# Two transformer layers with attention mixers, gated FFNs and RMS norms

A Trainium2 kernel in raw Bass, and a series of changes to it. Each change is traced through the code, then its result is given.

The sync engine streams weight units into four `w_raw` buffers. ScalarE rounds almost every unit into `w_hi` (the last ones go into `h_hi`), VectorE subtracts to get the remainder `w_lo`, and PE forms each product with these weight units from three matmuls of high and low parts. In the two mixers ScalarE, VectorE and PE walk the same step lists, `SEQ0` and `SEQ1`, and each FFN is a software pipeline of up-projection, convolution, GELU, product and down-projection. For each RMS norm VectorE adds squares into `ssq`, PE sums them over partitions, and `ssq_added` counts one clearing and eight additions (nine for the last norm, whose last block is added in halves). All order between engines comes from explicit semaphore counts, and buffers such as `sq` (also `diag`) and the PSUM banks are reused under them.

## The inputs

The reference program's inputs, by name, type and shape:

~~~text
x: float32 [1, 512, 1024]
norm_mix: float32 [2, 1024]
norm_ffn: float32 [2, 1024]
norm_final: float32 [1024]
ab_w_in: float32 [1, 1024, 3088]
ab_w_gate2: float32 [1, 16, 256]
ab_b_gate: float32 [1, 256]
ab_gla_norm: float32 [1, 512]
ab_w_out: float32 [1, 1024, 1024]
c_w_qkv: float32 [1, 1024, 1536]
c_sinks: float32 [1, 16]
c_w_out: float32 [1, 1024, 1024]
rel_bias: float32 [32, 16]
ffn_w_up: float32 [2, 1024, 5632]
ffn_conv_w: float32 [2, 3, 5632]
ffn_conv_b: float32 [2, 5632]
ffn_w_down: float32 [2, 2816, 1024]
~~~

## The kernel

This version passes the check below. Parts that the changes do not touch are left out, as marked.

~~~python
from contextlib import ExitStack
import numpy as np
import concourse.bass as bass
from concourse import mybir
F32 = mybir.dt.float32
F32R = mybir.dt.float32r
BF16 = mybir.dt.bfloat16
ACT = mybir.ActivationFunctionType
ALU = mybir.AluOpType
AX = mybir.AxisListType
P = 128
T = 512
D = 1024
KC = D // P
TT = T // P
LAYERS = 2
CHUNK = 64
NCH = T // CHUNK
GH, GK, GV = 4, 64, 128
RANK = 16
TAU = 16.0
SH, SD = 8, 64
CH, CKV, CD = 16, 4, 64
DFF = 2816
FC = DFF // P
EPS = 1e-6
NEG = -1e30
RAW = 4
SPL = 2
UC = KC * P
# ... lines 31 to 33 left out
KG = GH * GK + RANK
# ... lines 35 to 37 left out
UP = 2 * FC
DRAIN = 3
DN = (6, 6, 5, 5)
DOFF = (0, 6, 12, 17)
# ... lines 42 to 48 left out
U_END = U_DN1 + 4 * KC
def parts_of(units):
    return [("unit", u, (q, q + 1)) for u in units for q in range(8)]
# ... lines 52 to 59 left out
def merged(fill, events):
    seq, at = [], 0
    for n, name, i in events:
        seq += fill[at:n] + [(name, i, None)]
        at = n
    return joined(seq + fill[at:])
def out_parts(c, blocks):
    return [("out", c, (k,)) for k in blocks]
# ... lines 68 to 84 left out
def mix0_order():
    q, k = parts_of([0]), parts_of([1])
    fill = q[:4] + k[:4] + q[4:] + k[4:] + parts_of(range(2, N0))
    fill += out_parts(0, (4, 5, 6)) + out_parts(1, (4, 5, 6)) + out_parts(0, (7,)) + out_parts(1, (7,))
    return merged(fill + out_parts(0, range(4)) + out_parts(1, range(4)), EVENTS0)
EVENTS1 = ((2, "split", 2), (6, "ssq", 0), (10, "rinv", 0), (10, "split", 3), (21, "split", 4), (26, "s", 0),
           (26, "split", 5), (28, "s_exp", 0), (32, "s", 1), (33, "split", 6), (33, "split", 7), (36, "s_norm", 0),
           (45, "s_exp", 1), (50, "split", 8), (51, "s", 2), (51, "s_norm", 1), (53, "s_exp", 2), (53, "t", 0),
           (58, "s_norm", 2), (58, "split", 9), (61, "s", 3), (61, "t", 1), (68, "s", 4), (70, "s_exp", 3),
           (70, "t", 2), (70, "s_exp", 4), (70, "s_norm", 3), (71, "split", 10), (76, "s_norm", 4),
           (77, "split", 11), (78, "t", 3), (79, "split", 12), (80, "s", 5), (83, "t", 4), (83, "s_exp", 5),
           (88, "o", 0), (89, "o", 1), (92, "split", 13), (92, "o", 2), (92, "s_norm", 5), (93, "o", 3),
           (96, "o", 4), (96, "t", 5), (96, "s", 6), (97, "o", 5), (98, "s", 7), (104, "split", 14),
           (105, "s_norm", 6), (105, "s_exp", 6), (106, "s_norm", 7), (106, "s_exp", 7), (107, "t", 6),
           (109, "t", 7), (110, "o", 6), (111, "o", 7))
def mix1_order():
    fill = parts_of(range(N1))
    for c in range(3):
        fill += out_parts(c, range(6))
    return merged(fill + [step for c in range(3) for step in out_parts(c, (6, 7))], EVENTS1)
SEQ0, SEQ1 = mix0_order(), mix1_order()
SPL1 = 3
THIRD0, THIRD1 = 2, 3
U_TWO = 20
def slot(u):
    if u < U_TWO:
        return (0, 1, THIRD0)[u % 3]
    return (U_MIX1 % 2, (U_MIX1 + 1) % 2, THIRD1)[(u - U_MIX1) % 3] if U_MIX1 <= u < U_UP1 else u % SPL
def slot_free(u):
    last = [k for k in range(u) if slot(k) == slot(u)]
    return max(last[-1] + 1 if last else 0, U_UP0 if slot(u) == THIRD1 else 0)
S_GAIN = 0
S_GLA = S_GAIN + 5 * KC
S_CONV = S_GLA + GH
S_SINK = S_CONV + LAYERS * UP * 4
S_END = S_SINK + CH // 2
ZOFF = (0, 512, 1024, 896)
ZW = (512, 384, 256, 128)
ZN = 1280
def trunk(nc, xT, w_mix0, w_mix1, w_up, w_down, small, wg2, bias, out):
    ctx = ExitStack()
    with ctx:
        def sb(name, shape, dt=F32, where=ctx):
            return where.enter_context(nc.sbuf_tensor(name, shape, dt))
        def sem(name):
            return ctx.enter_context(nc.semaphore(name))
# ... lines 131 to 134 left out
        eps_col = sb("eps_col", [P, 1])
        gelu_warm = sb("gelu_warm", [P, 1])
        sb("filler", [P, 32])
        x = sb("x", [P, KC, T])
        h_hi = sb("h_hi", [P, KC, T], F32R)
        h_lo = sb("h_lo", [P, KC, T], F32R)
        w_raw = [sb(f"w_raw{r}", [P, UC]) for r in range(RAW)]
        w_hi = [sb(f"w_hi{s}", [P, UC], F32R) for s in range(SPL)]
        w_lo = [sb(f"w_lo{s}", [P, UC], F32R) for s in range(SPL)]
        rinv = sb("rinv", [P, T])
        ssq = sb("ssq", [P, T])
        sq = sb("sq", [P, T])
        ident = sb("ident", [P, P])
        ones = sb("ones", [P, P])
        diag = sq
        m0 = ExitStack()
        def s0(name, shape, dt=F32):
            return sb(name, shape, dt, m0)
        ident_bf = s0("ident_bf", [P, P], BF16)
        negmask = s0("negmask", [P, P], BF16)
        negtri = s0("negtri", [P, P], F32R)
        negones = s0("negones", [P, P], F32R)
        tri_f = s0("tri_f", [P, P])
        tri16 = s0("tri16", [P, P])
        early = ExitStack()
        w_hi.append(sb("w_hi_early", [P, UC], F32R, early))
        w_lo.append(sb("w_lo_early", [P, UC], F32R, early))
        early.close()
        raT = s0("raT", [P, GH, T])
        qbT = s0("qbT", [P, SH // 2, T])
        kbT = s0("kbT", [P, SH // 2, T])
# ... lines 166 to 189 left out
        def s1(name, shape, dt=F32):
            return sb(name, shape, dt, m1)
# ... lines 192 to 216 left out
        ps = ctx.enter_context(nc.psum_tensor("ps", [P, 8, T], F32))
        zs = ps[:, 4:7, :].rearrange("p b t -> p (b t)")
        B_O = 7
        B_RES = 4
        B_G = 2
        B_Z = 4
        g_banks = ps[:, B_G:B_G + 2, :].rearrange("p b t -> p (b t)")
        B_SSQ, B_RINV = 6, 7
        B_SC, B_T, B_PV = 2, 4, 6
# ... lines 226 to 234 left out
        consts = sem("consts")
        consts_dve = sem("consts_dve")
        sq_ready = sem("sq_ready")
        ssq_added = sem("ssq_added")
        hi_ready = sem("hi_ready")
        lo_ready = sem("lo_ready")
        x_updated = sem("x_updated")
        ssq_col = sem("ssq_col")
        var_ready = sem("var_ready")
        rcol_ready = sem("rcol_ready")
        diag_ready = sem("diag_ready")
        rbc_done = sem("rbc_done")
        rinv_ready = sem("rinv_ready")
        a_taken = sem("a_taken")
        b_taken = sem("b_taken")
        sb_z = sem("sb_z")
        sb_abs = sem("sb_abs")
        sb_e = sem("sb_e")
        sb_ln = sem("sb_ln")
        sb_sp = sem("sb_sp")
        sb_hi = sem("sb_hi")
        sb_lo = sem("sb_lo")
        sb_sum = sem("sb_sum")
        sb_w = sem("sb_w")
        sb_pv = sem("sb_pv")
        oc_hi_ready = sem("oc_hi_ready")
        oc_lo_ready = sem("oc_lo_ready")
        silu_done = sem("silu_done")
        g_t = sem("g_t")
        g_tcopy = sem("g_tcopy")
        g_z = sem("g_z")
# ... lines 266 to 315 left out
        def gain_at(n, c):
            return par[:, bass.ds(S_GAIN + n * KC + c, 1)]
        def blk(t, c):
            return t[:, bass.ds(c, 1), :].rearrange("p o t -> p (o t)")
        B_PARTS = {"vb": 4, "va": 4, "kg": 3, "v": 2}
        B_COLS = {"vb": SH * SD, "va": GH * GV, "kg": KG, "v": CKV * CD}
        def a_before(units, u):
            return sum(n not in B_PARTS for n, _ in units[:u])
        def a_bank0(a):
            return B_Z + a if a < 2 else a % 2
        def a_bank1(a):
            return a % 2 + (B_T if a in (2, 3) else 0)
        def out_bank(c, units):
            if units is MIX1 and c in (2, 3):
                return B_SC + c - 2
            return (a_before(units, len(units)) + c) % 2 if c < 2 else B_RES + c % 2
        def b_tile(tt, n_cols):
            return ps[:, tt, 0:n_cols]
        def v_tile(tt, n_cols):
            return ps[:, B_PV + tt // 2, (tt % 2) * n_cols:(tt % 2 + 1) * n_cols]
        def b_before(units, u):
            return TT * sum(n in B_PARTS and i == B_PARTS[n] - 1 for n, i in units[:u])
        def b_order(a):
            return (a % 2, 1 - a % 2, 2, 3)
        A_MIX0, B_MIX0 = a_before(MIX0, N0), b_before(MIX0, N0)
        N_CONSTS = 16
        WARM = 14
        NADD = KC + 1
        TH = T // 2
        def tok_half(half):
            return slice(half * TH, half * TH + TH)
        def last_w(t, k):
            return t[:, :, :].rearrange("p c t -> p (c t)")[:, DOFF[k] * P:(DOFF[k] + DN[k]) * P]
        B_LAST = (0, 1)
        B_RBC = (7, 4)
        SSQ_AT, RBC_AT, EARLY = 5, 14, 5
        def x_pair(i):
            return xT[:, 2 * i * T:(2 * i + 2) * T].rearrange("p (c t) -> p c t", t=T)
        def o1_psum(b):
            return ps[:, B_PV + b, :].rearrange("p (c e q) -> p e c q", e=2, q=CHUNK)
        def by_head(t):
            return t.rearrange("p (h c) -> p h c", h=2)
        def o1_half(t, g, b):
            return t[:, 2 * g:2 * g + 2, b * T // 2:(b + 1) * T // 2].rearrange("p e (c q) -> p e c q", q=CHUNK)
        block = ctx.enter_context(nc.Block())
        @block.sync
        def _(sp):
            def unit(u, r, src, cols=UC):
                sp.wait_ge(w_lo_ready, u - (RAW - 1))
                sp.dma_start(w_raw[r][:, 0:cols], src).then_inc(w_loaded[r], 16)
            def one(t, i):
                return t[bass.ds(i, 1)].rearrange("o p c -> (o p) c")
            for u in range(RAW):
                sp.dma_start(w_raw[u][:, :], w_mix0[u]).then_inc(w_loaded[u], 16)
                if u < 2:
                    i = 3 * u
                    sp.dma_start(x[:, 2 * i:2 * i + 2, :], x_pair(i)).then_inc(x_loaded[i], 16)
            sp.dma_start(wg2_sb[:, :], wg2).then_inc(wg2_loaded, 16)
            with sp.Fori(1, U_UP0 // RAW) as i:
                for k in range(RAW):
                    unit(RAW * i + k, k, one(w_mix0, RAW * i + k))
            for u in range(U_UP0 // RAW * RAW, U_UP0):
                unit(u, u % RAW, w_mix0[u])
            def ffn(layer, u_up, u_dn):
                with sp.Fori(0, UP // RAW) as i:
                    for k in range(RAW):
                        unit(u_up + k + RAW * i, (u_up + k) % RAW, one(w_up, layer * UP + k + RAW * i))
                with sp.Fori(0, KC) as i:
                    for k in range(len(DN)):
                        src = w_down[bass.ds(layer * KC + i, 1), :, DOFF[k] * P:(DOFF[k] + DN[k]) * P]
                        unit(u_dn + k + RAW * i, (u_dn + k) % RAW,
                             src.rearrange("o p c -> (o p) c"), DN[k] * P)
            ffn(0, U_UP0, U_DN0)
            with sp.Fori(0, (N1 + KC) // RAW) as i:
                for k in range(RAW):
                    unit(U_MIX1 + k + RAW * i, (U_MIX1 + k) % RAW, one(w_mix1, k + RAW * i))
            ffn(1, U_UP1, U_DN1)
            for half in range(2):
                for c in range(0, KC, 2):
                    sp.wait_ge(out_ready, KC * half + c + 2)
                    dst = out[:, c * T:(c + 2) * T].rearrange("p (c t) -> p c t", t=T)[:, :, tok_half(half)]
                    sp.dma_start(dst, x[:, c:c + 2, tok_half(half)]).then_inc(out_written, 16)
            sp.wait_ge(out_written, 16 * KC)
        @block.gpsimd
        def _(pool):
            n = [0]
            def step(ins):
                ins.then_inc(consts, 1)
                n[0] += 1
                pool.wait_ge(consts, n[0])
# ... lines 406 to 430 left out
            for half in range(2):
                cols = slice(2 * half, 2 * half + 2)
                pool.wait_ge(var_ready, 2 * LAYERS + half + 1)
                g.tensor_tensor(rinv_col[:, cols], var_col[:, cols], mhalf[:, cols], ALU.pow).then_inc(rcol_ready, 1)
        @block.scalar
        def _(act):
            s = nc.scalar
            def hi(u, gen, r, cols=UC):
                act.wait_ge(w_loaded[r], 16 * gen + 16)
                act.wait_ge(unit_done, u - (SPL - 1))
                s.activation(w_hi[r % SPL][:, 0:cols], w_raw[r][:, 0:cols], ACT.Copy).then_inc(w_hi_ready, 1)
            def hi_static(u):
                r, n = u % RAW, slot(u)
                act.wait_ge(w_loaded[r], 16 * (u // RAW) + 16)
                act.wait_ge(unit_done, slot_free(u))
                s.activation(w_hi[n][:, 0:UC], w_raw[r][:, :], ACT.Copy).then_inc(w_hi_ready, 1)
            def norm_tile(norm, c, r, last=False):
                act.wait_ge(x_updated, r + 1)
                act.wait_ge(ssq_added, norm * NADD + 1 + c)
                if not last:
                    s.activation(blk(h_hi, c), blk(x, c), ACT.Copy, scale=gain_at(norm, c)).then_inc(hi_ready, 1)
                s.activation(sq[:, :], blk(x, c), ACT.Square).then_inc(sq_ready, 1)
            def rinv_copy(norm):
                act.wait_ge(rbc_done, norm + 1)
                s.activation(rinv[:, :], ps[:, B_RINV, :], ACT.Copy).then_inc(rinv_ready, 1)
            act.dma_start(par[:, :], small).then_inc(par_loaded, 16)
            for i in (1, 2):
                act.dma_start(x[:, 2 * i:2 * i + 2, :], x_pair(i)).then_inc(x_loaded[i], 16)
            for c in range(KC):
                if c % 4 == 0:
                    act.wait_ge(w_loaded[c // 4], 16)
                    s.activation(w_hi[c // 4][:, :], w_raw[c // 4][:, :], ACT.Copy).then_inc(w_hi_ready, 1)
                if c == 0:
                    act.wait_ge(par_loaded, 16)
                if c % 2 == 0:
                    act.wait_ge(x_loaded[c // 2], 16)
                s.activation(h_hi[:, c, :], x[:, c, :], ACT.Copy, scale=gain_at(0, c)).then_inc(hi_ready, 1)
            def b_evac(dst, n_cols, src, tiles):
                for tt in tiles:
                    s.activation(dst[:, tt, :], src(tt, n_cols), ACT.Copy,
                                 scale=rinv_col[:, tt:tt + 1]).then_inc(b_taken, 1)
            for name, i, span in SEQ0:
                if name == "unit":
                    n, part = MIX0[i]
                    if n in B_PARTS and part == B_PARTS[n] - 1:
                        dst, order = {"vb": vb, "va": va, "kg": kg}[n], b_order(a_before(MIX0, i))
                        if span[0] < 4 <= span[1]:
                            act.wait_ge(b_half, b_before(MIX0, i + 1) // TT)
                            b_evac(dst, B_COLS[n], b_tile, order[0:2])
                        if span[1] == 8:
                            act.wait_ge(unit_done, i + 1)
                            b_evac(dst, B_COLS[n], b_tile, order[2:4])
                elif name == "split":
                    hi_static(i)
                elif name == "sq":
                    for c in range(4 * i, 4 * i + 4):
                        s.activation(sq0[c], x[:, c, :], ACT.Square).then_inc(sq_ready, 1)
                elif name == "rinv":
                    rinv_copy(0)
                elif name == "z":
                    act.wait_ge(sb_z, i + 1)
                    act.wait_ge(sb_sp, i)
                    s.activation(sbE[:, :], zs[:, 0:ZN], ACT.Abs).then_inc(sb_abs, 1)
                elif name == "z_exp":
                    act.wait_ge(sb_abs, i + 1)
                    s.activation(sbE[:, :], sbE[:, :], ACT.Exp, scale=-1.0).then_inc(sb_e, 1)
                elif name == "z_ln":
                    act.wait_ge(sb_e, i + 1)
                    s.activation(sbE[:, :], sbE[:, :], ACT.Ln, bias=1.0).then_inc(sb_ln, 1)
                elif name == "sfx":
                    act.wait_ge(sb_sum, i + 1)
                    act.wait_ge(sb_pv, i // 2)
                    s.activation((sbS if i % 2 else sbW)[:, :], zs[:, 0:ZN], ACT.Exp).then_inc(sb_w, 1)
                elif name == "pv":
                    act.wait_ge(sb_pv, i + 1)
                    s.activation(oc_hi[:, GH + i, :], ps[:, B_O, :], ACT.Copy).then_inc(oc_hi_ready, 1)
                elif name == "gz":
                    act.wait_ge(g_z, 1)
# ... lines 509 to 519 left out
                elif name == "go":
                    act.wait_ge(g_o, i + 1)
                    s.activation(oF[:, 2 * i:2 * i + 2, :].rearrange("p a t -> p (a t)"), g_banks, ACT.Copy).then_inc(g_ocopy, 1)
                elif name == "gn":
                    act.wait_ge(g_osum, i + 1)
# ... lines 525 to 529 left out
                elif name == "silu":
                    act.wait_ge(a_taken, a_before(MIX0, MIX0.index(("ra", 2 * i + 1))) + 1)
                    s.activation(raT[:, 2 * i:2 * i + 2, :], raT[:, 2 * i:2 * i + 2, :], ACT.Silu).then_inc(silu_done, 1)
                elif name == "gout":
                    for h in (2 * i, 2 * i + 1):
                        act.wait_ge(g_out, h + 1)
                        s.activation(oc_hi[:, h, :], oF[:, h, :], ACT.Copy).then_inc(gla_hi_ready, 1)
            def w_out(norm, u0, r0, ahead):
                for c in range(KC):
                    if c + ahead < KC + SPL:
                        hi_static(u0 + c + ahead)
                    norm_tile(norm, c, r0 + c)
            def ffn(layer, norm, u_up, u_dn, r0, next_cols, last):
                act.wait_ge(warmed, layer)
                s.activation(gelu_warm[:, :], par[:, 0:1], ACT.Gelu_apprx_tanh).then_inc(warmed, 1)
                def up_hi(i, k, cols=UC):
                    hi(u_up + k + SPL + 4 * i, (u_up + k + SPL) // RAW + i, (u_up + k + SPL) % RAW, cols)
                def mid(i, k):
                    m, pair = layer * UP + k + 4 * i, layer * FC + k // 2 + 2 * i
                    taps = S_CONV + (layer * UP + k) * 4 + 16 * i
                    if k >= 4 or not isinstance(i, int) or pair >= 2:
                        act.wait_ge(ylo_ready if k % 2 else y_mul, pair - 1)
                    act.wait_ge(u_scaled, m + 1)
                    s.activation(cv[k % 4][:, :], us[k % 2][:, 2:2 + T], ACT.Identity,
                                 bias=par[:, bass.ds(taps + 3, 1)],
                                 scale=par[:, bass.ds(taps + 2, 1)]).then_inc(u_mid, 1)
                def gelu(i, k):
                    act.wait_ge(conv2, layer * UP + k + 4 * i + 1)
                    s.activation(cv[k % 4][:, :], cv[k % 4][:, :], ACT.Gelu_apprx_tanh).then_inc(gelu_done, 1)
                def y_hi_part(i, k):
                    act.wait_ge(y_mul, layer * FC + k // 2 + 2 * i + 1)
                    s.activation(blk(y_hi, k // 2 + 2 * i), cv[(k + 1) % 4][:, :], ACT.Copy).then_inc(yhi_ready, 1)
                def later_stages(i, k):
                    static = isinstance(i, int)
                    if k % 2 == 0 and not (static and 4 * i + k < 2) and not (static and 4 * i + k > UP):
                        gelu(i, k - 2)
                    if k % 2 == 0 and not (static and 4 * i + k < 4):
                        y_hi_part(i, k - 4)
# ... lines 568 to 585 left out
                def down_hi(i, kk, cols):
                    hi(u_dn + kk + SPL + 8 * i, (u_dn + kk + SPL) // RAW + 2 * i, (u_dn + kk + SPL) % RAW, cols)
# ... lines 588 to 591 left out
                def last_hi(k):
                    u = u_dn + 4 * (KC - 1) + k
                    act.wait_ge(w_loaded[u % RAW], 16 * (u // RAW) + 16)
                    act.wait_ge(unit_done, u_dn)
                    s.activation(last_w(h_hi, k), w_raw[u % RAW][:, 0:DN[k] * P], ACT.Copy).then_inc(w_hi_ready, 1)
                def last_squares():
                    for half in range(2):
                        act.wait_ge(x_updated, r0 + KC + half)
                        act.wait_ge(ssq_added, (norm + 1) * NADD + KC)
                        s.activation(sq[:, tok_half(half)], x[:, KC - 1, tok_half(half)],
                                     ACT.Square).then_inc(sq_ready, 1)
# ... lines 603 to 619 left out
            for name, i, span in SEQ1:
# ... lines 621 to 647 left out
                elif name == "t":
                    act.wait_ge(c_t, i + 1)
                    s.activation(prTs[i][:, :, :].rearrange("p c k -> p (c k)"),
                                 ps[:, B_T:B_T + 2, :].rearrange("p b t -> p (b t)"), ACT.Copy).then_inc(c_tc, 1)
                elif name == "o":
                    act.wait_ge(c_pv, i + 1)
                    s.activation(o1_half(o1_hi, i // 2, i % 2), o1_psum(i % 2), ACT.Copy).then_inc(o1_hi_ready, 1)
            w_out(3, U_OUT1, 2 * KC, SPL1)
            ffn(1, 3, U_UP1, U_DN1, 3 * KC, None, True)
        @block.vector
        def _(dve):
            v = nc.vector
            def lo(u, r, cols=UC):
                dve.wait_ge(w_hi_ready, u + 1)
                v.tensor_tensor(w_lo[r % SPL][:, 0:cols], w_raw[r][:, 0:cols],
                                w_hi[r % SPL][:, 0:cols].bitcast(F32), ALU.subtract).then_inc(w_lo_ready, 1)
            def lo_static(u):
                dve.wait_ge(w_hi_ready, u + 1)
                v.tensor_tensor(w_lo[slot(u)][:, 0:UC], w_raw[u % RAW][:, :], w_hi[slot(u)][:, 0:UC].bitcast(F32),
                                ALU.subtract).then_inc(w_lo_ready, 1)
            def add_sq(norm, c, squares=sq[:, :]):
                dve.wait_ge(sq_ready, norm * KC + 1 + c)
                dve.wait_ge(ssq_added, norm * NADD + 1 + c)
                v.tensor_tensor(ssq[:, :], ssq[:, :], squares, ALU.add).then_inc(ssq_added, 1)
            def h_lo_part(norm, c):
                dve.wait_ge(hi_ready, norm * KC + 1 + c)
                v.scalar_tensor_tensor(blk(h_lo, c), blk(x, c), gain_at(norm, c),
                                       blk(h_hi, c).bitcast(F32), ALU.mult, ALU.subtract).then_inc(lo_ready, 1)
            def res_add(c, bank, units):
                dve.wait_ge(unit_done, units)
                v.tensor_tensor(blk(x, c), ps[:, bank, :], blk(x, c), ALU.add).then_inc(x_updated, 1)
            def res_split(norm, c, r, last=False):
                if not last:
                    dve.wait_ge(x_updated, r + 1)
                    h_lo_part(norm, c)
                add_sq(norm, c)
            def rms(norm):
                dve.wait_ge(ssq_col, norm + 1)
                v.tensor_scalar(var_col[:, :], ps[:, B_SSQ, 0:TT], 1.0 / D, EPS, ALU.mult, ALU.add).then_inc(var_ready, 1)
                if norm < 2 * LAYERS:
                    v.memset(ssq[:, :], 0.0).then_inc(ssq_added, 1)
                dve.wait_ge(rcol_ready, norm + 1)
                v.tensor_tensor(diag[:, :].rearrange("p (a t) -> p a t", a=TT),
                                ident[:, :].unsqueeze(1).broadcast_to([P, TT, P]),
                                rinv_col[:, :].unsqueeze(2).broadcast_to([P, TT, P]), ALU.mult).then_inc(diag_ready, 1)
            v.memset(ssq[:, :], 0.0).then_inc(ssq_added, 1)
            for c in range(KC):
                if c % 4 == 0:
                    lo_static(c // 4)
                h_lo_part(0, c)
            dve.wait_ge(consts, N_CONSTS)
            v.tensor_copy(ident_bf[:, :], ident[:, :]).then_inc(consts_dve, 1)
            v.tensor_copy(negtri[:, :], tri_f[:, :]).then_inc(consts_dve, 1)
            v.tensor_scalar(negones[:, :], ones[:, :], -1.0, None, ALU.mult).then_inc(consts_dve, 1)
            def a_evac0(u):
# ... lines 703 to 708 left out
                else:
                    dst, width = (qbT, SD) if n == "qb" else (qaT, GK)
                    ins = v.scalar_tensor_tensor(dst[:, i, :], src, width ** -0.5, rinv[:, :], ALU.mult, ALU.mult)
                ins.then_inc(a_taken, 1)
            for name, i, span in SEQ0:
                if name == "unit" and span[1] == 8:
# ... lines 715 to 720 left out
                        add_sq(0, c, sq0[c])
                elif name == "ssq":
                    rms(0)
                elif name == "rinv":
                    dve.wait_ge(rinv_ready, 1)
                    a_evac0(0)
                    a_evac0(1)
                elif name == "z_soft":
                    dve.wait_ge(sb_ln, i + 1)
                    dve.wait_ge(sb_pv, i // 2)
                    v.scalar_tensor_tensor(sbS[:, :], zs[:, 0:ZN], 0.0, sbE[:, :], ALU.max, ALU.add).then_inc(sb_sp, 1)
                    dve.wait_ge(sb_sp, i + 1)
                    v.tensor_copy(sbH[:, :], sbS[:, :]).then_inc(sb_hi, 1)
                    dve.wait_ge(sb_hi, i + 1)
                    v.tensor_tensor(sbL[:, :], sbS[:, :], sbH[:, :].bitcast(F32), ALU.subtract).then_inc(sb_lo, 1)
                elif name == "pv":
                    dve.wait_ge(oc_hi_ready, i + 1)
                    v.tensor_tensor(oc_lo[:, GH + i, :], ps[:, B_O, :],
                                    oc_hi[:, GH + i, :].bitcast(F32), ALU.subtract).then_inc(oc_lo_ready, 1)
                elif name == "gz":
                    dve.wait_ge(g_t, 1)
                    v.tensor_copy(gaT[0:RANK, :], ps[0:RANK, B_G, :]).then_inc(g_tcopy, 1)
                elif name == "gz_v":
                    dve.wait_ge(g_ln, 1)
                    v.scalar_tensor_tensor(gL[:, :], g_banks, 0.0, gE[:, :], ALU.min, ALU.subtract).then_inc(g_log, 1)
                elif name == "gd_v":
                    dve.wait_ge(g_exp, 1)
                    keys = kg[:, :, 0:GH * GK]
                    v.tensor_tensor(keys, gE[:, :].rearrange("p (a n) -> p a n", a=TT), keys, ALU.mult).then_inc(g_kd, 1)
                elif name == "gkv_v":
                    dve.wait_ge(g_kv, i + 1)
# ... lines 752 to 778 left out
            def w_out(norm, u0, r0, units, ahead):
                for c in range(KC):
                    res_add(c, out_bank(c, units), u0 + c + 1)
                    if c + ahead < KC + SPL:
                        lo_static(u0 + c + ahead)
                    res_split(norm, c, r0 + c)
            def ffn(layer, norm, u_up, u_dn, r0, next_cols, last):
                def up_lo(i, k, cols=UC):
                    lo(u_up + k + SPL + 4 * i, (u_up + k + SPL) % RAW, cols)
                def up_scale(i, k):
                    dve.wait_ge(unit_done, u_up + k + 1 + 4 * i)
                    if not isinstance(i, int) or 4 * i + k >= 2:
                        dve.wait_ge(conv2, layer * UP + k - 1 + 4 * i)
                    v.tensor_tensor(us[k % 2][:, 2:2 + T], ps[:, k, :], rinv[:, :], ALU.mult).then_inc(u_scaled, 1)
# ... lines 793 to 801 left out
                def y_product(i, k):
                    dve.wait_ge(conv2, layer * UP + k + 4 * i + 2)
                    dve.wait_ge(gelu_done, layer * FC + k // 2 + 2 * i + 1)
                    v.tensor_tensor(cv[(k + 1) % 4][:, :], cv[(k + 1) % 4][:, :], cv[k % 4][:, :],
                                    ALU.mult).then_inc(y_mul, 1)
                def y_lo_part(i, k):
                    dve.wait_ge(yhi_ready, layer * FC + k // 2 + 2 * i + 1)
                    p = k // 2 + 2 * i
                    v.tensor_tensor(blk(y_lo, p), cv[(k + 1) % 4][:, :], blk(y_hi, p).bitcast(F32),
                                    ALU.subtract).then_inc(ylo_ready, 1)
# ... lines 812 to 842 left out
                def down_lo(i, kk, cols):
                    lo(u_dn + kk + SPL + 8 * i, (u_dn + kk + SPL) % RAW, cols)
# ... lines 845 to 848 left out
                def last_lo(k):
                    u = u_dn + 4 * (KC - 1) + k
                    dve.wait_ge(w_hi_ready, u + 1)
                    v.tensor_tensor(last_w(h_lo, k), w_raw[u % RAW][:, 0:DN[k] * P],
                                    last_w(h_hi, k).bitcast(F32), ALU.subtract).then_inc(w_lo_ready, 1)
# ... lines 854 to 938 left out
            def last_scale(half, c0, c1):
                dve.wait_ge(rbc_done, 2 * LAYERS + half + 1)
                for c in range(c0, c1):
                    v.scalar_tensor_tensor(x[:, c, tok_half(half)], x[:, c, tok_half(half)], gain_at(2 * LAYERS, c),
                                           ps[:, B_RBC[half], 0:TH], ALU.mult, ALU.mult).then_inc(out_ready, 1)
# ... lines 944 to 963 left out
        def _(pe):
            mm = nc.tensor.matmul
            def three(dst, w, m, first, last, shared=False):
                mm(dst, w[0], m[0], start=first, stop=False, skip_group_check=shared)
                mm(dst, w[0], m[1], start=False, stop=False, skip_group_check=shared)
                return mm(dst, w[1], m[0], start=False, stop=last, skip_group_check=shared)
            def w_blocks(s, c, n=P):
                return tuple(t[s][:, c * n:(c + 1) * n] for t in (w_hi, w_lo))
# ... lines 972 to 981 left out
            def b_unit(u, part, parts, tile, n_cols, span=(0, 8), a_taken_by=None):
# ... lines 983 to 987 left out
                for step in range(span[0] * steps // 8, span[1] * steps // 8):
# ... lines 989 to 991 left out
                    if a_taken_by is not None and c == 0 and tt == 1:
                        pe.wait_ge(a_taken, a_taken_by)
                    tok = slice(tt * P, (tt + 1) * P)
                    ins = three(tile(tt, n_cols), (h_hi[:, c, tok], h_lo[:, c, tok]), w_blocks(slot(u), k, n_cols),
# ... lines 996 to 1000 left out
            def ssq_mm(norm):
                if norm == 0:
                    pe.wait_ge(consts, N_CONSTS)
                pe.wait_ge(ssq_added, NADD * (norm + 1))
                for tt in range(TT):
                    ins = mm(ps[:, B_SSQ, tt:tt + 1], ssq[:, tt * P:(tt + 1) * P], ones[:, 0:1],
                             start=True, stop=True)
                ins.then_inc(ssq_col, 1)
            def rinv_mm(norm):
                pe.wait_ge(diag_ready, norm + 1)
                mm(ps[:, B_RINV, :], ones[:, :], diag[:, :], start=True, stop=True).then_inc(rbc_done, 1)
            def out_blocks(units, u0, c, blocks, first, last, o_hi, o_lo, ready):
                if first:
# ... lines 1014 to 1020 left out
            def out_tiles(units, u0, r0, o_hi, o_lo):
                for c in range(3 if units is MIX1 else 2, KC):
                    if c >= (6 if units is MIX1 else 4):
                        pe.wait_ge(x_updated, r0 + c - 1)
                    out_blocks(units, u0, c, range(KC), True, True, o_hi, o_lo, lambda k: None)
            def is_first(seq, at):
                return all(step[:2] != seq[at][:2] for step in seq[:at])
            def is_last(seq, at):
                return all(step[:2] != seq[at][:2] for step in seq[at + 1:])
            def ffn(layer, norm, u_up, u_dn, r0, last):
                def up(i, k):
                    pe.wait_ge(u_scaled, layer * UP + k - 3 + 4 * i)
                    a_unit(u_up + k + 4 * i, (u_up + k) % SPL, k)
                a_unit(u_up, slot(u_up), 0, norm * KC)
                ssq_mm(norm)
                a_unit(u_up + 1, slot(u_up + 1), 1)
                rinv_mm(norm)
                a_unit(u_up + 2, slot(u_up + 2), 2)
                a_unit(u_up + 3, slot(u_up + 3), 3)
                with pe.Fori(1, UP // 4) as i:
                    for k in range(4):
                        up(i, k)
                def down_pair(i, first):
                    for j in range(2):
                        if not (first and r0 == 0):
                            pe.wait_ge(x_updated, r0 + j - 1 + 2 * i)
                        for k in range(4):
                            kk = u_dn + 4 * j + k
                            pe.wait_ge(w_lo_ready, kk + 1 + 8 * i)
                            if first and j == 0:
                                pe.wait_ge(ylo_ready, layer * FC + DOFF[k] + DN[k])
                            for b in range(DN[k]):
                                c = DOFF[k] + b
                                ins = three(ps[:, B_RES + j, :], w_blocks(kk % SPL, b),
                                            (y_hi[:, c, :], y_lo[:, c, :]), c == 0, c == FC - 1)
                            ins.then_inc(unit_done, 1)
                down_pair(0, True)
                with pe.Fori(1, KC // 2 - (1 if last else 0)) as i:
                    down_pair(i, False)
                if last:
                    down_tail(u_dn, r0)
            def down_tail(u_dn, r0):
                pe.wait_ge(x_updated, r0 + KC - 3)
                for k in range(4):
# ... lines 1065 to 1070 left out
                    ins.then_inc(unit_done, 1)
                pe.wait_ge(u_scaled, LAYERS * UP)
                for half in range(2):
                    toks = tok_half(half)
# ... lines 1075 to 1089 left out
            def last_sum(half):
                pe.wait_ge(ssq_added, NADD * 2 * LAYERS + KC + half + 1)
                for tt in (2 * half, 2 * half + 1):
                    ins = mm(ps[:, B_SSQ, tt:tt + 1], ssq[:, tt * P:(tt + 1) * P], ones[:, 0:1], start=True, stop=True)
                ins.then_inc(ssq_col, 1)
            def last_rbc(half):
                pe.wait_ge(diag_ready, 2 * LAYERS + half + 1)
                mm(ps[:, B_RBC[half], 0:TH], ones[:, :], diag[:, tok_half(half)],
                   start=True, stop=True).then_inc(rbc_done, 1)
            pe.wait_ge(consts, 3)
            for _ in range(WARM):
                mm(ps[:, B_RINV, 0:P], ones[:, :], ones[:, :], start=True, stop=True)
            for at, (name, i, span) in enumerate(SEQ0):
                if name == "unit":
# ... lines 1104 to 1113 left out
                    else:
                        if a >= 4 and span[0] == 0:
                            pe.wait_ge(a_taken, a - 1)
                        if b_done and span[0] == 0:
                            after_group = MIX0[i - 1][0] in B_PARTS
                            pe.wait_ge(b_taken, b_done - TT + 1 if after_group else b_done)
                        a_unit(i, slot(i), a_bank0(a), 0 if i < 2 else None, span)
                elif name == "ssq":
                    ssq_mm(0)
                elif name == "rinv":
                    rinv_mm(0)
                elif name == "z":
                    j, rows = i // 2, slice(SD * (i % 2), SD * (i % 2) + SD)
                    pe.wait_ge(a_taken, a_before(MIX0, MIX0.index(("kb", j))) + 1)
                    pe.wait_ge(consts_dve, 3)
                    pe.wait_ge(sb_w, i)
                    for b in (0, 1, 3, 2):
                        mm(zs[:, ZOFF[b]:ZOFF[b] + ZW[b]], kbT[rows, j, b * P:(b + 1) * P],
                           qbT[rows, j, b * P:T], start=b != 3, stop=False, skip_group_check=True)
                    for b in range(TT):
                        ins = mm(zs[:, ZOFF[b]:ZOFF[b] + P], ident_bf[:, :], negmask[:, :],
                                 start=False, stop=False, skip_group_check=True)
                    ins.then_inc(sb_z, 1)
                elif name == "sfx":
                    pe.wait_ge(sb_lo, i + 1)
                    for b in range(TT):
                        for c in range(b, TT):
                            lhs = negtri if c == b else negones
                            dst = zs[:, ZOFF[b] + (c - b) * P:ZOFF[b] + ZW[b]]
                            for part in (sbH, sbL):
                                ins = mm(dst, lhs[:, :], part[:, ZOFF[c]:ZOFF[c] + ZW[c]],
                                         start=False, stop=c == TT - 1 and part is sbL, skip_group_check=True)
                    ins.then_inc(sb_sum, 1)
                elif name == "pv":
# ... lines 1148 to 1155 left out
                elif name == "gt":
                    pe.wait_ge(b_taken, b_before(MIX0, MIX0.index(("kg", 2)) + 1))
                    for tt in range(TT):
                        ins = nc.tensor.transpose(ps[0:RANK, B_G, tt * P:(tt + 1) * P], kg[:, tt, GH * GK:KG],
# ... lines 1160 to 1194 left out
                elif name == "go":
                    pe.wait_ge(a_taken, a_before(MIX0, MIX0.index(("qa", 1))) + 1)
                    pe.wait_ge(g_state, 2 * NCH)
                    if i:
# ... lines 1199 to 1213 left out
                elif name == "out":
                    if is_first(SEQ0, at):
                        pe.wait_ge(a_taken, A_MIX0 - 1 + i)
                    def ready(k):
                        pe.wait_ge(*((gla_lo_ready, k + 1) if k < GH else (oc_lo_ready, k - GH + 1)))
                    out_blocks(MIX0, U_OUT0, i, span, is_first(SEQ0, at), is_last(SEQ0, at), oc_hi, oc_lo, ready)
            out_tiles(MIX0, U_OUT0, 0, oc_hi, oc_lo)
            ffn(0, 1, U_UP0, U_DN0, KC, False)
            for at, (name, i, span) in enumerate(SEQ1):
                if name == "unit":
# ... lines 1224 to 1227 left out
                    else:
                        if a >= 4 and span[0] == 0:
                            pe.wait_ge(a_taken, A_MIX0 + a - 1)
                        a_unit(U_MIX1 + i, slot(U_MIX1 + i), a_bank1(a), 2 * KC if i == 0 else None, span)
                elif name == "ssq":
# ... lines 1233 to 1235 left out
                elif name == "s":
                    g, half = i // 2, i % 2
                    for unit in (("k", g // 2), ("q", 2 * g + 1)):
                        pe.wait_ge(a_taken, A_MIX0 + a_before(MIX1, MIX1.index(unit)) + 1)
                    pe.wait_ge(c_pad, 1)
                    pe.wait_ge(c_bias, i)
# ... lines 1242 to 1248 left out
                elif name == "t":
                    if i == 0:
                        pe.wait_ge(a_taken, A_MIX0 + 4)
                    pe.wait_ge(c_p, i + 1)
                    pe.wait_ge(c_tc, i)
# ... lines 1254 to 1274 left out
                elif name == "out":
                    if is_first(SEQ1, at):
                        if i < 2:
                            pe.wait_ge(a_taken, A_MIX0 + a_before(MIX1, N1) - 1 + i)
                        else:
                            pe.wait_ge(c_bias, CH // 2)
                    def ready(k):
                        pe.wait_ge(o1_lo_ready, 2 * (k // 2) + 2)
# ... lines 1283 to 1285 left out
def t5_bucket(rel):
    buckets, far = 32, 128
    nb = buckets // 2
    exact = nb // 2
    n = np.abs(rel)
    large = exact + (np.log(np.maximum(n, 1) / exact) / np.log(far / exact) * (nb - exact)).astype(np.int32)
    return (np.where(rel > 0, nb, 0) + np.where(n < exact, n, np.minimum(large, nb - 1))).astype(np.int32)
def stationary(w):
    k, n = w.shape
    return w.reshape(k // P, P, n // P, P).transpose(2, 1, 0, 3).reshape(n // P, P, k)
def moving(w):
    k, n = w.shape
    per = UC // n
    parts = -(-k // (P * per))
    w = np.concatenate([w, np.zeros((parts * per * P - k, n), w.dtype)])
    units = w.reshape(parts, per, P, n).transpose(0, 2, 1, 3).reshape(parts, P, per * n)
    return np.concatenate([units, np.zeros((parts, P, UC - per * n), w.dtype)], axis=2)
def columns(a):
    a = np.asarray(a)
    return np.moveaxis(a.reshape(*a.shape[:-1], a.shape[-1] // P, P), -1, 0).reshape(P, -1)
def kernel(x, norm_mix, norm_ffn, norm_final, ab_w_in, ab_w_gate2, ab_b_gate, ab_gla_norm, ab_w_out,
# ... lines 1307 to 1345 left out
    aps = {n: nc.dram_tensor(n, a.shape, F32, kind="ExternalInput").ap() for n, a in arrays.items()}
    out = nc.dram_tensor("out", (P, KC * T), F32, kind="ExternalOutput").ap()
# ... lines 1348 to 1350 left out
def columns_of_tokens(a):
    return a.T.reshape(KC, P, T).transpose(1, 0, 2).reshape(P, KC * T)
~~~

## The check

Each version is built for the chip and then run in the instruction-level simulator with its race detector on. The run must end, and the outputs must be finite and agree with the reference within bounds. A version can fail by a data race (a PSUM bank conflict among them), a semaphore race, a deadlock, NaN or inf, wrong values, a read of memory that it has not written, or a refusal by the build. The simulator fills memory that was never written with NaN and refuses most reads of bytes that still belong to an earlier tile.

## Change 1, to the kernel above

~~~diff
--- before.py
+++ after.py
@@ -103,6 +103,11 @@
         fill += out_parts(c, range(6))
     return merged(fill + [step for c in range(3) for step in out_parts(c, (6, 7))], EVENTS1)
 SEQ0, SEQ1 = mix0_order(), mix1_order()
+def swap_before(j):
+    steps = [(name, i) for name, i, _ in SEQ0]
+    before = steps[:steps.index(("z", 2 * j - 1))] if j else []
+    running = max([i for name, i in before if name == "unit"], default=0)
+    return max(running, MIX0.index(("kb", j))) + RAW + 1
 SPL1 = 3
 THIRD0, THIRD1 = 2, 3
 U_TWO = 20
@@ -147,6 +152,8 @@
         ident = sb("ident", [P, P])
         ones = sb("ones", [P, P])
         diag = sq
+        q_swap, k_swap = sq, ssq
+        FIRST_SWAPPED = 1
         m0 = ExitStack()
         def s0(name, shape, dt=F32):
             return sb(name, shape, dt, m0)
@@ -247,6 +254,7 @@
         rinv_ready = sem("rinv_ready")
         a_taken = sem("a_taken")
         b_taken = sem("b_taken")
+        sb_swapped = sem("sb_swapped")
         sb_z = sem("sb_z")
         sb_abs = sem("sb_abs")
         sb_e = sem("sb_e")
@@ -371,10 +379,18 @@
                     i = 3 * u
                     sp.dma_start(x[:, 2 * i:2 * i + 2, :], x_pair(i)).then_inc(x_loaded[i], 16)
             sp.dma_start(wg2_sb[:, :], wg2).then_inc(wg2_loaded, 16)
-            with sp.Fori(1, U_UP0 // RAW) as i:
-                for k in range(RAW):
-                    unit(RAW * i + k, k, one(w_mix0, RAW * i + k))
-            for u in range(U_UP0 // RAW * RAW, U_UP0):
+            def swap_halves(j):
+                sp.wait_ge(a_taken, a_before(MIX0, MIX0.index(("kb", j))) + 1)
+                if j:
+                    sp.wait_ge(sb_z, 2 * j)
+                for dst, t in ((q_swap, qbT), (k_swap, kbT)):
+                    for half in range(2):
+                        sp.dma_start(dst[SD * (1 - half):SD * (2 - half), :],
+                                     t[SD * half:SD * half + SD, j, :]).then_inc(sb_swapped, 16)
+            for u in range(RAW, U_UP0):
+                for j in range(SH // 2):
+                    if u == swap_before(j):
+                        swap_halves(j)
                 unit(u, u % RAW, w_mix0[u])
             def ffn(layer, u_up, u_dn):
                 with sp.Fori(0, UP // RAW) as i:
@@ -684,7 +700,7 @@
             def rms(norm):
                 dve.wait_ge(ssq_col, norm + 1)
                 v.tensor_scalar(var_col[:, :], ps[:, B_SSQ, 0:TT], 1.0 / D, EPS, ALU.mult, ALU.add).then_inc(var_ready, 1)
-                if norm < 2 * LAYERS:
+                if 0 < norm < 2 * LAYERS:
                     v.memset(ssq[:, :], 0.0).then_inc(ssq_added, 1)
                 dve.wait_ge(rcol_ready, norm + 1)
                 v.tensor_tensor(diag[:, :].rearrange("p (a t) -> p a t", a=TT),
@@ -733,6 +749,8 @@
                     v.tensor_copy(sbH[:, :], sbS[:, :]).then_inc(sb_hi, 1)
                     dve.wait_ge(sb_hi, i + 1)
                     v.tensor_tensor(sbL[:, :], sbS[:, :], sbH[:, :].bitcast(F32), ALU.subtract).then_inc(sb_lo, 1)
+                    if i == SH - 1:
+                        v.memset(ssq[:, :], 0.0).then_inc(ssq_added, 1)
                 elif name == "pv":
                     dve.wait_ge(oc_hi_ready, i + 1)
                     v.tensor_tensor(oc_lo[:, GH + i, :], ps[:, B_O, :],
@@ -1127,9 +1145,15 @@
                     pe.wait_ge(a_taken, a_before(MIX0, MIX0.index(("kb", j))) + 1)
                     pe.wait_ge(consts_dve, 3)
                     pe.wait_ge(sb_w, i)
+                    if i >= FIRST_SWAPPED:
+                        pe.wait_ge(sb_swapped, 64 * (j + 1))
+                    other = slice(SD * (1 - i % 2), SD * (2 - i % 2))
                     for b in (0, 1, 3, 2):
-                        mm(zs[:, ZOFF[b]:ZOFF[b] + ZW[b]], kbT[rows, j, b * P:(b + 1) * P],
-                           qbT[rows, j, b * P:T], start=b != 3, stop=False, skip_group_check=True)
+                        kT, qT = kbT[rows, j, :], qbT[rows, j, :]
+                        if i >= FIRST_SWAPPED and b in (1, 3):
+                            kT, qT = k_swap[other, :], q_swap[other, :]
+                        mm(zs[:, ZOFF[b]:ZOFF[b] + ZW[b]], kT[:, b * P:(b + 1) * P], qT[:, b * P:T],
+                           start=b != 3, stop=False, skip_group_check=True)
                     for b in range(TT):
                         ins = mm(zs[:, ZOFF[b]:ZOFF[b] + P], ident_bf[:, :], negmask[:, :],
                                  start=False, stop=False, skip_group_check=True)
~~~

The change has DMAs copy `qbT` and `kbT` with partition halves exchanged into `sq` and `ssq`, feeds some `z` matmuls from them, and moves a clearing of `ssq`. Two things are to be checked: whether the waits in `swap_halves` can be met without weight loads queued behind them, and whether `sq` and `ssq` are free of other use from first copy to last read.

`swap_halves(j)` waits for the `a_taken` count that the `z` steps of pair j also await, and for j above 0 for `sb_z` at 2j. With m as the maximum in `swap_before`, loads through m + 4 stand ahead of it, and they need no split past unit m, which PE starts before any step that reads the copies of pair j. The first load behind is unit m + 5's, whose `hi_static` must in any case wait until unit m + 2 or a later one leaves its slot. PE runs unit m + 2 after `("kb", j)` and step 2j - 1, so nothing behind is needed.

`ssq_mm(0)` and `rinv_mm(0)` have read `ssq` and `diag` before `rinv_ready` lets `a_evac0(0)` raise `a_taken`, so the first copy follows both. A later swap follows step 2j - 1, since matmuls complete in program order (the Trainium skill, "TensorE: Matmul & The Clock Gate"). Readers await 64 per pair, the full four DMAs of 16. After step 7, `sb_z` at 8 leads through `sb_ln` to the moved `memset`, which lifts `ssq_added` from 9 to 10. `norm_tile` awaits that 10 before writing `sq`. Both places hold. Blocks 1 and 3, which share bank 5, come from the same partitions, so within a `z` step no bank takes two row tiles.

Verdict: it passes the check.

Result: the version passed the check.

## Change 2, on top of change 1

~~~diff
--- before.py
+++ after.py
@@ -1148,9 +1148,9 @@
                     if i >= FIRST_SWAPPED:
                         pe.wait_ge(sb_swapped, 64 * (j + 1))
                     other = slice(SD * (1 - i % 2), SD * (2 - i % 2))
-                    for b in (0, 1, 3, 2):
+                    for b in (0, 1, 2, 3):
                         kT, qT = kbT[rows, j, :], qbT[rows, j, :]
-                        if i >= FIRST_SWAPPED and b in (1, 3):
+                        if i >= FIRST_SWAPPED and b in (1, 2):
                             kT, qT = k_swap[other, :], q_swap[other, :]
                         mm(zs[:, ZOFF[b]:ZOFF[b] + ZW[b]], kT[:, b * P:(b + 1) * P], qT[:, b * P:T],
                            start=b != 3, stop=False, skip_group_check=True)
~~~

The change issues the `z` matmuls in the order 0, 1, 2, 3 and takes blocks 1 and 2, instead of 1 and 3, from the swapped copies. Two things are to be checked: whether matmuls from different row groups never write one PSUM bank at the same time, and whether block 3, with `start=False`, finds its bank's written-bits cleared by block 1.

`zs` starts at bank 4 and a bank holds 512 columns. By `ZOFF` and `ZW`, block 0 fills bank 4, block 1 takes columns 512 to 895 and block 3 columns 896 to 1023, both in bank 5, and block 2 lies in bank 6. Each matmul contracts 64 partitions, so partitions 0 to 63 and 64 to 127 are two row tiles of the array. At `i = 1`, the first swapped step, `rows` is 64 to 128 and `other` is 0 to 64. Block 1 now comes from `k_swap[other, :]` and block 3 from `kbT[rows, j, :]`: two row tiles, one bank, all four quadrants.

No semaphore wait stands between them; only block 2 is issued in between, into another bank. The Trainium skill, "PSUM — Partial Sum Buffer", says that different row tiles may not access one bank at the same time and that software must order them; trn2 reports such a collision as an error.

The written-bits are not at fault: block 1 has `start=True`, is issued before block 3, and clears all of bank 5. The unordered pair of writes to bank 5 fails as a race.

Verdict: it fails with a data race.

Result: the version failed with a data race.

~~~text
PsumBankConflict: PSUM bank conflict (core 0): PE WRITE(ps) and the earlier PE WRITE(ps) both use PSUM bank 5, partitions 0-31, and nothing orders them: the earlier instruction is PE instruction #208 and engine PE is only synchronized with PE instructions through #194. PSUM collision: two Tensor Engine matmuls from different row tiles (stationary operands at SBUF partitions 0 and 64, tiling mode 64x128) write the same PSUM bank quadrant (partitions 0-127 and 0-127) without ordering. The PE array runs different row tiles of one tiling mode concurrently; on trn2 this is NRT error 1004 (PSUM_COLLISION) at 4 or more fp32 columns per matmul and silently wrong sums at 1-2 columns. Order the two with a semaphore wait, or put them on different banks. (neuron-cc's scheduler fences such pairs, in a pass concourse does not run; Tile serializes the accesses to each PSUM bank.)
[cut]
~~~

## Change 3, on top of change 1

~~~diff
--- before.py
+++ after.py
@@ -700,7 +700,7 @@
             def rms(norm):
                 dve.wait_ge(ssq_col, norm + 1)
                 v.tensor_scalar(var_col[:, :], ps[:, B_SSQ, 0:TT], 1.0 / D, EPS, ALU.mult, ALU.add).then_inc(var_ready, 1)
-                if 0 < norm < 2 * LAYERS:
+                if norm < 2 * LAYERS:
                     v.memset(ssq[:, :], 0.0).then_inc(ssq_added, 1)
                 dve.wait_ge(rcol_ready, norm + 1)
                 v.tensor_tensor(diag[:, :].rearrange("p (a t) -> p a t", a=TT),
~~~

The change makes `rms(0)` clear `ssq` and increment `ssq_added` again, while the clearing after the last `z_soft` step stays. Two things are to be checked: whether the memset in `rms(0)` is ordered before the DMAs that fill `k_swap`, and whether the `ssq_added` counts awaited from norm 1 on still stand for the additions they name.

The `memset` in `rms(0)` stands after `dve.wait_ge(ssq_col, norm + 1)`, so `ssq_mm(0)` has finished reading. Behind it in VectorE's strict FIFO queue come the `diag` product and, after `rinv_ready`, `a_evac0(0)` and `a_evac0(1)`, which raise `a_taken`. `swap_halves(0)` waits on `a_taken` before its DMAs write `k_swap`, which is `ssq`. The clearing is therefore ordered before the copies.

`ssq_added` is 1 after the first `memset` and 9 after the eight additions of norm 0. `rms(0)` now makes it 10, and the clearing after `z_soft` step 7 makes it 11. Each norm's waits allow for `NADD = 9` events, but ten now come after the first `memset` and before the first addition of norm 1. Those additions raise the count from 11 to 12 at `c = 0`, to 18 at `c = 6` and to 19 at `c = 7`.

`ssq_mm(1)` waits for `NADD * (norm + 1)`, 18, and so is released by the seventh addition. PE may read `ssq` while VectorE's eighth `add_sq` has yet to write it: a data race, which on a chip could drop that block's squares.

Verdict: it fails with a data race.

Result: the version failed with a data race.

~~~text
RaceCondition: Single-core race (core 0)
READ(ssq) without proper synchronization with prior op WRITE(ssq) which is DVE instruction #156, but this READ is only synchronized with DVE instructions through #155.
Prior Instruction I-1986 : DVE TensorTensor wait:S[ssq_added]>=17 out=[dt.float32@ssq_set:[[512, 128], [1, 512]]] in=[dt.float32@ssq_set:[[512, 128], [1, 512]], dt.float32@sq_set:[[512, 128], [1, 512]]] op=AluOpType.add  update:S[ssq_added]++1
Current Instruction I-4406 :  PE Matmult wait:S[ssq_added]>=18 out=[dt.float32@ps_set+3072:[[4096, 128], [1, 1]]] in=[dt.float32@ones_set:[[128, 128], [1, 1]], dt.float32@ssq_set:[[512, 128], [1, 128]]] start_tensor_calc=True stop_tensor_calc=True tile_size=(128, 128) tile_position=(0, 0) 
~~~
